# A change to a kernel

A Trainium2 kernel in raw Bass. Each change is traced through the code before it is run; then its result is given, and at the end why.

## The inputs

From the reference program:

~~~python
D_MODEL = 1024
BATCH = 1
SEQ = 128
DEPTH = 2
DEC_BATCH = 1
DEC_SEQ = 256
PAST_LEN = 128
GRID_W = 64
ROPE_BASE = 10000.0
N_HEADS = 8
N_KV_HEADS = 2
GROUPS = N_HEADS // N_KV_HEADS
HEAD_DIM = 64
WINDOW = 128
BLOCK = 128
Q_DIM = N_HEADS * HEAD_DIM
KV_DIM = N_KV_HEADS * HEAD_DIM
POOL_SIZES = (2, 4, 8, 16)
N_POOL_GROUPS = len(POOL_SIZES)
POOL_DIM = D_MODEL // 2
POOL_GROUP_DIM = POOL_DIM // N_POOL_GROUPS
IN_DIM = Q_DIM + 2 * KV_DIM + POOL_DIM
MIX_OUT = Q_DIM + POOL_DIM
CONV_DIM = D_MODEL
CONV_WIDTH = 31
N_KEYS = 128
N_EXPERTS = N_KEYS * N_KEYS
PEER_HEADS = 8
PEER_QDIM = 256
PEER_HALF = PEER_QDIM // 2
PEER_TOPK = 16
PEER_CHUNK = 128
N_ATTN_LAYERS = (DEPTH + 1) // 2
N_CONV_LAYERS = DEPTH // 2
EPS = 1e-6
NEG = -1e30
kernel_name = "hybrid_prefix_diffusion_step"
_drawn_inputs = setup_inputs
def setup_inputs(seed: int = 0) -> dict:
    key = jax.random.key(seed)
    ks = iter(jax.random.split(key, 40))
    nrm = lambda shape, s=1.0: jax.random.normal(next(ks), shape, jnp.float32) * s
    D = D_MODEL
    L, LA, LC = DEPTH, N_ATTN_LAYERS, N_CONV_LAYERS
    return {
        'x_prompt': nrm((BATCH, SEQ, D)),
        'x_sample': nrm((DEC_BATCH, DEC_SEQ, D)),
        'c': nrm((DEC_BATCH, D)),
        'cache_k': nrm((DEC_BATCH, LA, PAST_LEN, N_KV_HEADS, HEAD_DIM)),
        'cache_v': nrm((DEC_BATCH, LA, PAST_LEN, N_KV_HEADS, HEAD_DIM)),
        'c_ctx': nrm((D,)),
        'mod_w': nrm((L, D, 6 * D), 0.5 * D ** -0.5),
        'mod_b': nrm((L, 6 * D), 0.02),
        'norm_mix_g': 1.0 + nrm((L, D), 0.1),
        'norm_ffn_g': 1.0 + nrm((L, D), 0.1),
        'w_in': nrm((LA, D, IN_DIM), D ** -0.5),
        'attn_sink': nrm((LA, N_HEADS)),
        'w_pool': nrm((LA, N_POOL_GROUPS, POOL_GROUP_DIM, POOL_GROUP_DIM), POOL_GROUP_DIM ** -0.5),
        'pool_scale': 1.0 + nrm((LA, POOL_DIM), 0.1),
        'w_out': nrm((LA, MIX_OUT, D), MIX_OUT ** -0.5),
        'conv_w1': nrm((LC, D, 2 * CONV_DIM), D ** -0.5),
        'conv_b1': nrm((LC, 2 * CONV_DIM), 0.02),
        'conv_dw': nrm((LC, CONV_WIDTH, CONV_DIM), CONV_WIDTH ** -0.5),
        'conv_dw_b': nrm((LC, CONV_DIM), 0.02),
        'conv_ln_g': 1.0 + nrm((LC, CONV_DIM), 0.1),
        'conv_ln_b': nrm((LC, CONV_DIM), 0.02),
        'conv_w2': nrm((LC, CONV_DIM, D), CONV_DIM ** -0.5),
        'conv_b2': nrm((LC, D), 0.02),
        'peer_wq': nrm((L, D, PEER_HEADS * PEER_QDIM), D ** -0.5),
        'peer_keys': nrm((L, PEER_HEADS, 2, N_KEYS, PEER_HALF), PEER_HALF ** -0.5),
        'peer_u': nrm((L, N_EXPERTS, D), D ** -0.5),
        'peer_v': nrm((L, N_EXPERTS, D), 1.0),
        'final_norm_g': 1.0 + nrm((D,), 0.1),
    }
def setup_inputs(seed=0):
    import zlib
    import numpy as np
    out = dict(_drawn_inputs(seed))
    spreads = {}
    factors = {'attn_sink': 6.1,
     'conv_b1': 4.651,
     'conv_dw_b': 3.775,
     'conv_ln_b': 4.989,
     'conv_b2': 3.75}
    for name, (base, spread) in spreads.items():
        noise = np.random.default_rng([zlib.crc32(name.encode()), seed]).standard_normal(out[name].shape)
        drawn = base * np.exp(spread * noise) if base else spread * noise
        out[name] = __import__('jax').numpy.asarray(drawn.astype(out[name].dtype))
    for name, factor in factors.items():
        out[name] = (out[name] * factor).astype(out[name].dtype)
    return out
~~~

## The kernel

This version passes the check below. Parts that the changes do not touch are left out, as marked.

~~~python
from contextlib import ExitStack
import concourse.bass as bass
from concourse import mybir
import numpy as np
ALU = mybir.AluOpType
ACT = mybir.ActivationFunctionType
AX = mybir.AxisListType
F32 = mybir.dt.float32
F32R = mybir.dt.float32r
BF16 = mybir.dt.bfloat16
U32 = mybir.dt.uint32
P = 128
D = 1024
KC = D // P
CTX = 128
LAT = 256
T = CTX + LAT
NT = T // P
# ... lines 19 to 21 left out
GRID_W = 64
HEAD_DIM = 64
N_HEADS = 8
PAIRS = N_HEADS // 2
SCALE = HEAD_DIM ** -0.5
WINDOW = 128
PAST = 128
POOL_SIZES = (2, 4, 8, 16)
NG = len(POOL_SIZES)
PAD = max(POOL_SIZES) // 2
POOL_W = PAD + CTX + PAD + LAT + PAD
CONV_WIDTH = 31
CPAD = CONV_WIDTH // 2
CONV_IN = CPAD + CTX + CPAD + LAT + CPAD
CONV_OUT = CONV_IN - 2 * CPAD
CONV_DVE = 6
N_KEYS = 128
PEER_HEADS = 8
HS = 2 * PEER_HEADS
TOPK = 16
LOWEST = -3.0e38
TOK = 4
# ... lines 44 to 50 stand in the diff
SETS = CHUNK // TOK
WORK = 16600
RING = 4
LEAD = 2
MOD_BLOCKS = DEPTH * 6 * KC
MSLOTS = 4
# ... lines 57 to 61 left out
M0, R0 = {}, {}
_m = _r = 0
for _name, _count in SEGMENTS:
    M0[_name], R0[_name] = _m, _r
# ... lines 66 to 71 stand in the diff
        return
    engine.wait_ge(semaphore, count)
def rounds(engine, count, body, peel=False):
# ... lines 75 to 78 left out
def constants():
# ... lines 80 to 82 left out
    rows = (t // GRID_W).astype(np.float32)[None, :] * freqs[:, None]
    cols = (t % GRID_W).astype(np.float32)[None, :] * freqs[:, None]
    ang = np.concatenate([rows, rows, cols, cols, rows, rows, cols, cols], 0).astype(np.float32)
    turn = np.zeros((P, P), np.float32)
# ... lines 87 to 95 left out
    inv = np.zeros((P, NG, T), np.float32)
# ... lines 97 to 105 left out
def build(nc, io):
    ctx = ExitStack()
    with ctx:
        def sb(name, shape, dt=F32):
            return ctx.enter_context(nc.sbuf_tensor(name, shape, dt))
        def sem(name):
            return ctx.enter_context(nc.semaphore(name))
        x = sb("x", [P, KC, T])
        hf = sb("hf", [P, KC, T])
        h_hi = sb("h_hi", [P, KC, T], F32R)
        h_lo = sb("h_lo", [P, KC, T], F32R)
        raw = sb("raw", [P, RING, D])
        w_hi = sb("w_hi", [P, RING, D], F32R)
        w_lo = sb("w_lo", [P, RING, D], F32R)
# ... lines 120 to 129 left out
        sink = sb("sink", [P, N_HEADS])
        pool_scale = sb("pool_scale", [P, NG])
# ... lines 132 to 135 left out
        turn = sb("turn", [P, P])
# ... lines 137 to 139 left out
        iota16 = sb("iota16", [P, TOPK])
        stat = sb("stat", [P, 4, CONV_OUT])
        work = sb("work", [P, WORK])
        ps = ctx.enter_context(nc.psum_tensor("ps", [P, 8, 512], F32))
        PROJ = 0
        ACC = 2
# ... lines 146 to 152 left out
        def region(*shape, at=None):
            if at is not None:
                place[0] = at
            n = int(np.prod(shape))
            v = work[:, place[0]:place[0] + n]
            place[0] += n
            assert place[0] <= WORK, place[0]
            names = "abcd"[:len(shape)]
            return v if len(shape) == 1 else v.rearrange(
                f"p ({' '.join(names)}) -> p {' '.join(names)}", **dict(zip(names, shape)))
# ... lines 163 to 165 left out
        inv = region(NG, T)
        w_pool = region(NG, P)
        cache_k = region(PAST)
        cache_v = region(P)
        qk = region(5, T)
        turned = region(5, LAT)
        v_nat = region(NT, P)
        u_pad = region(NG, POOL_W)
# ... lines 174 to 180 stand in the diff
        conv = region(KC, CONV_OUT)
        conv_sq = region(KC, CONV_OUT)
        glu = region(2, 2, T)
        odd = region(2, CONV_OUT)
        stage = region(2, N_KEYS, CHUNK, at=0)
# ... lines 186 to 195 stand in the diff
        col_key = region(2, T)
# ... lines 197 to 204 stand in the diff
        small_loaded = sem("small_loaded")
        keys_loaded = sem("keys_loaded")
        first_loaded = sem("first_loaded")
        c_loaded = sem("c_loaded")
        mod_raw = [sem(f"mod_raw{j}") for j in range(MSLOTS)]
        raw_ready = [sem(f"raw_ready{j}") for j in range(RING)]
# ... lines 211 to 218 left out
        lo_ready = sem("lo_ready")
        block_done = sem("block_done")
        proj_taken = sem("proj_taken")
# ... lines 222 to 227 left out
        operand_ready = sem("operand_ready")
        dve_order = sem("dve_order")
        act_order = sem("act_order")
        turn_done = sem("turn_done")
        roped = sem("roped")
        logits_done = sem("logits_done")
        max_ready = sem("max_ready")
        exp_ready = sem("exp_ready")
        logits_read = sem("logits_read")
        p_ready = sem("p_ready")
        pt_done = sem("pt_done")
# ... lines 239 to 246 stand in the diff
        gelu_done = sem("gelu_done")
        a_stored = [sem(f"a_stored{j}") for j in range(4)]
        top_ready = sem("top_ready")
# ... lines 250 to 284 left out
        small = [
            (sink[:, :], io["sink"]), (pool_scale[:, :], io["pool_scale"]),
            (b1[:, :], io["b1"]), (dw[:, :, :], io["dw"]), (cvecs[:, :, :], io["cvecs"]),
            (turn[:, :], io["c_turn"]), (ident[:, :], io["c_ident"]), (cos, io["c_cos"]), (sin, io["c_sin"]),
            (mask, io["c_mask"]), (inv, io["c_inv"]), (w_pool, io["w_pool"]), (cache_k, io["cache_k"]),
            (cache_v, io["cache_v"]),
# ... lines 291 to 293 left out
        def _(sp):
# ... lines 295 to 400 left out
            for k in range(0, KC, 2):
                sp.wait_ge(out_ready, k + 2)
                sp.dma_start(io["y"][:, k:k + 2], hf[:, k:k + 2, :]).then_inc(out_stored, 16)
# ... lines 404 to 406 left out
        def _(pool):
            nc.gpsimd.iota(iota_b[:, :], pattern=[[1, P]], base=0, channel_multiplier=0,
                           allow_small_or_imprecise_dtypes=True).then_inc(iota_ready, 1)
            nc.gpsimd.iota(iota16[:, :], pattern=[[1, TOPK]], base=0, channel_multiplier=0,
                           allow_small_or_imprecise_dtypes=True).then_inc(iota_ready, 1)
            def low(m, j):
# ... lines 413 to 422 stand in the diff
            order = [0]
            def settle(ins):
                order[0] += 1
                ins.then_inc(act_order, 1)
                act.wait_ge(act_order, order[0])
            def high(i, step, m, wait_free=True):
                count = i * (16 * step // RING) + 16 * (m // RING + 1)
                act.wait_ge(raw_ready[m % RING], count)
                if wait_free:
                    act.wait_ge(block_done, i * step + (m - RING + 1))
                nc.scalar.activation(w_hi[:, m % RING, :], raw[:, m % RING, :], ACT.Copy).then_inc(hi_ready, 1)
            def ahead(i, step, m):
                if m + LEAD < BLOCKS:
                    high(i, step, m + LEAD, wait_free=m + LEAD >= RING)
            def projected(i, step, m):
                act.wait_ge(block_done, i * step + (m + 1))
# ... lines 439 to 461 left out
            def high_operand(k):
                nc.scalar.activation(h_hi[:, k, :], hf[:, k, :], ACT.Copy).then_inc(hi_part, 1)
            def gated(name, layer, part):
                m0 = M0[name]
                act.wait_ge(mod_ready, [MOD_EARLY - 2 * KC, MOD_BLOCKS][layer] // MSLOTS)
                with act.Fori(0, 2) as i:
                    for j in range(4):
                        ahead(i, 4, m0 + j)
                        projected(i, 4, m0 + j)
                        for g, start, n in SEGS:
# ... lines 472 to 474 left out
                            last = nc.scalar.activation(
                                hf[:, bass.ds(k, 1), start:start + n],
                                ps[:, PROJ + (R0[name] + j) % 2, start:start + n].unsqueeze(1), ACT.Identity,
                                scale=mod[:, col, g:g + 1].rearrange("p a b -> p (a b)"), bias=bias)
                        last.then_inc(proj_taken, 1)
            def attention():
                act.wait_ge(small_loaded, 16 * len(small))
                for c in range(10):
# ... lines 483 to 486 left out
                    src = ps[:, PROJ + (R0["in"] + c) % 2, :]
                    if c < 5:
                        last = nc.scalar.activation(qk[:, c, :], src[:, 0:T], ACT.Copy)
                    elif c < 9:
                        for g, start, n in SEGS:
                            at = PAD * (g + 1) + start
                            last = nc.scalar.activation(u_pad[:, c - 5, at:at + n], src[:, start:start + n], ACT.Copy)
                    else:
                        last = nc.scalar.activation(v_nat.rearrange("p n d -> p (n d)"), src[:, 0:T], ACT.Copy)
                    last.then_inc(proj_taken, 1)
                act.wait_ge(proj_taken, R0["in"] + 10)
                act.dma_start(io["state_k"], qk[:, 4, 0:CTX]).then_inc(state_out, 16)
# ... lines 499 to 536 stand in the diff
                    for j in range(4):
                        ahead(i, 4, M0["w1"] + j)
                        projected(i, 4, M0["w1"] + j)
                        src = ps[:, PROJ + (R0["w1"] + j) % 2, 0:T]
                        s = j // 2
                        if j % 2 == 0:
                            since(act, glu_out, i * 2)
                            nc.scalar.activation(glu[:, s, 0, :], src, ACT.Sigmoid,
                                                 bias=b1[:, bass.ds(i * 2 + (KC + s), 1)]).then_inc(proj_taken, 1)
                        else:
                            nc.scalar.activation(glu[:, s, 1, :], src, ACT.Identity,
                                                 bias=b1[:, bass.ds(i * 2 + s, 1)]).then_inc(proj_taken, 1)
                rounds(act, 4, gates, peel=True)
                for c in range(KC - CONV_DVE):
                    for j in range(CONV_WIDTH):
# ... lines 552 to 555 left out
                        nc.scalar.activation(diag[:, j, :], ident[:, :], ACT.Copy,
                                             scale=dw[:, CONV_DVE + c, j:j + 1]).then_inc(diag_ready, 1)
# ... lines 558 to 575 left out
            def scores(layer):
# ... lines 577 to 581 left out
                def queries(i):
# ... lines 583 to 589 left out
                    def take(j):
                        act.wait_ge(s_done, i * 4 + (layer * HS + j + 1))
                        nc.scalar.activation(
                            s_all[:, :, bass.ds(i * 4 + j, 1), :].rearrange("p n a k -> p n (a k)"),
                            ps[:, ACC + j, 0:T].rearrange("p (n k) -> p n k", n=NT), ACT.Copy).then_inc(s_taken, 1)
# ... lines 595 to 603 left out
            def gelu(layer, i, step, m, r, count):
# ... lines 605 to 607 left out
                nc.scalar.activation(ga[:, j, :], ps[:, PROJ + r % 2, 0:T], ACT.Gelu).then_inc(proj_taken, 1)
                act.wait_ge(proj_taken, i * step + (r + 1))
                act.dma_start(one(a_dram, i * step + count), ga[:, j, :]).then_inc(a_stored[j], 16)
            def experts(layer):
                m0, r0 = M0[f"u{layer}"], R0[f"u{layer}"]
                def plain(i, first=0, count=4):
                    for j in range(first, first + count):
# ... lines 615 to 621 stand in the diff
                    for j in range(2 * SETS):
                        b = UBLOCKS + j
                        ahead(i, 2 * SETS, m0 + b)
                        gelu(layer, i, 2 * SETS, m0 + b, r0 + b, b)
# ... lines 626 to 630 left out
                        nc.scalar.activation(
                            stage[:, s, :, tok:tok + TOK].rearrange("p k t -> p t k"),
                            ps[:, ACC + j % HOTS, :].rearrange("p (t k) -> p t k", k=N_KEYS), ACT.Copy).then_inc(g_taken, 1)
# ... lines 634 to 666 left out
        def _(dve):
            order = [0]
            def settle(ins):
                order[0] += 1
                ins.then_inc(dve_order, 1)
                dve.wait_ge(dve_order, order[0])
# ... lines 673 to 675 left out
            def broad(ap, shape, *axes):
                for a in axes:
                    ap = ap.unsqueeze(a)
                return ap.broadcast_to(shape)
# ... lines 680 to 745 left out
                def low(k):
                    parts[0] += 1
                    dve.wait_ge(hi_part, parts[0])
                    for g, start, count in SEGS:
                        cols = slice(start, start + count)
                        last = stt(h_lo[:, k, cols], hf[:, k, cols], mod_col(layer, 3 * which, k, g),
                                   h_hi[:, k, cols].bitcast(F32), ALU.add, ALU.subtract)
                    last.then_inc(operand_ready, 1)
                pipelined(scaled, low)
            def low_operand(k):
                parts[0] += 1
                dve.wait_ge(hi_part, parts[0])
                tt(h_lo[:, k, :], hf[:, k, :], h_hi[:, k, :].bitcast(F32), ALU.subtract).then_inc(operand_ready, 1)
            def square(k):
                tt(hf[:, k, :], x[:, k, :], x[:, k, :], ALU.mult).then_inc(sq_ready, 1)
            def residual(name):
                for k in range(KC):
                    dve.wait_ge(proj_taken, R0[name] + k + 1)
                    settle(tt(x[:, k, :], x[:, k, :], hf[:, k, :], ALU.add))
                    square(k)
            def attention():
                with dve.Fori(MOD_FIRST // MSLOTS, (MOD_EARLY - 8) // MSLOTS) as i:
                    mod_four(i)
                dve.wait_ge(small_loaded, 16 * len(small))
                dve.wait_ge(turn_done, 1)
                rot = ps[:, ACC:ACC + 3, :].rearrange("p a b -> p (a b)")[:, 0:5 * LAT].rearrange(
                    "p (c t) -> p c t", c=5)
# ... lines 773 to 793 stand in the diff
                    dve.wait_ge(logits_done, n + 1)
                    if n >= 2:
                        dve.wait_ge(pt_done, n - 1)
                    bank = ACC + 2 * b
                    ts(logits[:, b, 0:CTX], ps[:, bank, 0:CTX], SCALE, None, ALU.mult)
                    stt(logits[:, b, CTX:CTX + T], ps[:, bank, CTX:CTX + T], SCALE, mask[:, 0, :], ALU.mult, ALU.add)
                    stt(logits[:, b, CTX + T:CTX + 2 * T], ps[:, bank + 1, 0:T], SCALE, mask[:, 1, :],
                        ALU.mult, ALU.add).then_inc(logits_read, 1)
                    dve.wait_ge(logits_read, n + 1)
# ... lines 803 to 806 left out
                    ts(sm[:, b, 1, :], sm[:, b, 1, :], -1.0, None, ALU.mult).then_inc(max_ready, 1)
                def back(n):
                    b = n % 2
                    dve.wait_ge(exp_ready, n + 1)
# ... lines 811 to 813 left out
                    for piece, width in enumerate((CTX, T, T)):
                        part = logits[:, b, start:start + width]
                        last = ts(part, part, sm[:, b, 4, piece:piece + 1], None, ALU.mult)
                        start += width
                    last.then_inc(p_ready, 1)
                front(0)
# ... lines 820 to 828 stand in the diff
                mod_scales([1])
                residual("out")
            def convolution():
                def product(i, s):
                    dve.wait_ge(proj_taken, i * 4 + (R0["w1"] + 2 * s + 2))
                    for g, start, n in SEGS:
                        at = CPAD * (g + 1) + start
# ... lines 836 to 838 left out
                def taps(k, first, end):
                    if first == 0:
                        dve.wait_ge(glu_out, k + 1)
                    for j in range(first, end):
                        src = a_pad[:, bass.ds(k, 1), j:j + CONV_OUT]
# ... lines 844 to 872 left out
                for k in range(KC):
                    tt(conv[:, k, :], conv[:, k, :], stat[:, 0, :], ALU.subtract).then_inc(centred, 1)
                dve.wait_ge(mean_done, 2)
                scale_of(ACC + 1, CONV_OUT)
                def scaled(k):
                    tt(conv[:, k, :], conv[:, k, :], stat[:, 2, :], ALU.mult).then_inc(z_ready, 1)
                pipelined(scaled, low_operand)
                residual("w2")
# ... lines 881 to 886 stand in the diff
                    for t, c in each:
                        last = nc.vector.max(vals[:, t, c, 0:8], s_all[:, t, c, :])
# ... lines 889 to 895 left out
                    for t, c in each:
                        last = nc.vector.max(vals[:, t, c, 8:16], s_all[:, t, c, :])
                    settle(last)
# ... lines 899 to 946 stand in the diff
                settle(nc.vector.tensor_reduce(gsum[:, 0, :], e, AX.X, ALU.add))
                settle(nc.vector.reciprocal(gsum[:, 1, :], gsum[:, 0, :]))
                tt(e, e, broad(gsum[:, 1, :], [P, NT * PEER_HEADS, TOPK], 2), ALU.mult).then_inc(sel_ready, 1)
# ... lines 950 to 973 left out
            def sweep(layer):
# ... lines 975 to 1005 left out
                for k in range(KC):
                    if k < KC - 1:
                        dve.wait_ge(y_done, layer * (KC - 1) + k + 1)
                    else:
                        dve.wait_ge(block_done, M0[f"v{layer}"] + N_KEYS)
                    for g, start, n in SEGS:
                        cols = slice(start, start + n)
# ... lines 1013 to 1025 left out
            normalise(2 * DEPTH)
        @block.tensor
        def _(pe):
# ... lines 1029 to 1052 stand in the diff
                    pe.wait_ge(sq_ready, n * KC + k + 1)
# ... lines 1054 to 1081 stand in the diff
                    if n >= 2:
                        pe.wait_ge(logits_read, n - 1)
                    bank = ACC + 2 * (n % 2)
                    mm(ps[:, bank, 0:CTX], qk[rows, c, 0:CTX], qk[rows, 4, 0:CTX], start=True, stop=True)
                    for b in range(2):
                        out = ps[:, bank, CTX:CTX + T] if b == 0 else ps[:, bank + 1, 0:T]
                        q = qk[rows, c, CTX + b * P:CTX + (b + 1) * P]
# ... lines 1089 to 1097 stand in the diff
                    flat = ps[:, 6:8, :].rearrange("p a b -> p (a b)")
                    for s in range(7):
# ... lines 1100 to 1127 stand in the diff
                    k = CONV_DVE + c
                    pe.wait_ge(glu_out, k + 1)
                    for j in range(CONV_WIDTH):
# ... lines 1131 to 1148 left out
            def scores(layer):
                m0, r0 = M0[f"wq{layer}"], R0[f"wq{layer}"]
                pe.wait_ge(keys_loaded, 16 * (layer + 1))
                def queries(i):
                    def score(j):
                        pe.wait_ge(proj_taken, i * 4 + (r0 + j + 1))
                        if j == 0:
                            since(pe, s_taken, i * 4 + layer * HS)
                        for t in range(NT):
                            last = mm(ps[:, ACC + j, t * P:(t + 1) * P], ga[:, j, t * P:(t + 1) * P],
# ... lines 1159 to 1165 stand in the diff
                    score(3)
                rounds(pe, HS // 4, queries, peel=True)
            def experts(layer):
                m0, r0 = M0[f"u{layer}"], R0[f"u{layer}"]
# ... lines 1170 to 1177 stand in the diff
                        last = nc.tensor.transpose(ps[:, ACC + a, t * P:(t + 1) * P], sel[:, s, t, :], ident[:, :])
                last.then_inc(cols_done, 1)
                def with_table(i):
# ... lines 1181 to 1227 left out
        rows, cols = w.shape
# ... lines 1229 to 1231 left out
    heads = [h for c in range(PAIRS) for h in (c, c + PAIRS)]
# ... lines 1233 to 1245 left out
        "sink": np.tile(i["attn_sink"][0][None, :], (P, 1)),
# ... lines 1247 to 1271 left out
    for n, shape in OUTS.items():
# ... lines 1273 to 1280 left out
~~~

## The check

Each version is built for the chip and then run in the instruction-level simulator with its race detector on. The run must end, and the outputs must be finite and agree with the reference within bounds. A version can fail by a data race, a semaphore race, a deadlock, NaN or inf, wrong values, a read of memory that it has not written, or a refusal by the build. The simulator fills memory that was never written with NaN and refuses most reads of bytes that still belong to an earlier tile. The race detector takes semaphore waits and drains, with what follows from them, as order. Queue order serves between TensorE's matmuls and transposes, except in the row-tile case below; on another engine it does not order a compute instruction's write after an earlier compute instruction's read, whatever the distance. It also counts as data races, when nothing orders them, two engines on one PSUM bank and 32-partition quadrant, reads included; two matmuls from different row tiles of one tiling mode into one bank and quadrant; and two Pool instructions in which different Q7 cores both read or both write the same 16 partitions, the cores being counted from each operand's start partition. A wait on an engine's compute instruction covers its earlier compute instructions. Most reads of SBUF or PSUM bytes last written under another tensor's name are refused, padding included.

## Change 1, to the kernel above

~~~diff
--- before.py
+++ after.py
@@ -44,7 +44,7 @@
 CHUNK = 32
 NCHUNK = T // CHUNK
 GBLOCKS = T // TOK
-TAIL = 2
+TAIL = 4
 UBLOCKS = N_KEYS - GBLOCKS - TAIL
 QUAD = 4
 HOTS = 4
@@ -66,6 +66,7 @@
     _m += _count
     _r += 0 if _name[0] == "v" else _count
 BLOCKS = _m
+AHEAD = 10 + LEAD
 SEGS = ((0, 0, CTX), (1, CTX, LAT))
 def since(engine, semaphore, count):
     if isinstance(count, int) and count <= 0:
@@ -174,7 +175,8 @@
         sum_a = region(NG, POOL_W)
         sum_b = region(NG, POOL_W)
         logits = region(2, CTX + 2 * (PAST + LAT))
-        p_t = region(CTX + 2 * (PAST + LAT))
+        p_t0 = region(CTX + 2 * (PAST + LAT))
+        p_t = (p_t0, turned.rearrange("p c t -> p (c t)")[:, 0:CTX + 2 * (PAST + LAT)])
         sm = region(2, 5, 3)
         pooled = region(NG, T)
         a_pad = region(KC, CONV_IN, at=0)
@@ -186,10 +188,10 @@
         s_all = region(NT, HS, N_KEYS, at=0)
         vals = region(NT, HS, TOPK)
         key_us = region(NT, HS, TOPK)
-        key_f = region(HS, TOPK)
-        pos_u = region(3, P)
-        pos_f = region(2, P)
-        top = region(P)
+        key_f = region(HS // 2, TOPK)
+        pos_u = region(3, P // 2)
+        pos_f = region(2, P // 2)
+        top = region(P // 2)
         after_topk = place[0]
         sel = region(4, NT, P, at=max(after_topk, 2 * N_KEYS * CHUNK))
         gsum = region(2, NT * PEER_HEADS)
@@ -197,8 +199,8 @@
         col_g = region(3, T)
         col_b = region(T // 2).bitcast(BF16)
         after_cols = place[0]
-        cand = hf[:, :, :].rearrange("p k t -> p (k t)")[:, 0:PEER_HEADS * TOPK * TOPK].rearrange(
-            "p (h a b) -> p h a b", h=PEER_HEADS, a=TOPK)
+        cand = hf[:, :, :].rearrange("p k t -> p (k t)")[:, 0:PEER_HEADS // 2 * TOPK * TOPK].rearrange(
+            "p (h a b) -> p h a b", a=TOPK, b=TOPK)
         g_in = region(2, NCHUNK, QUAD * CHUNK, at=after_cols)
         wf = region(2, T)
         a_in = region(4, T, at=2 * N_KEYS * CHUNK)
@@ -239,8 +241,10 @@
         pt_copied = sem("pt_copied")
         att_done = sem("att_done")
         att_taken = sem("att_taken")
+        window_done = sem("window_done")
         pooled_ready = sem("pooled_ready")
         mixed_done = sem("mixed_done")
+        mixed_taken = sem("mixed_taken")
         state_out = sem("state_out")
         s_done = sem("s_done")
         s_taken = sem("s_taken")
@@ -413,10 +417,36 @@
                 pool.wait_ge(hi_ready, m + 1)
                 nc.gpsimd.tensor_tensor(w_lo[:, j % RING, :], raw[:, j % RING, :],
                                         w_hi[:, j % RING, :].bitcast(F32), ALU.subtract).then_inc(lo_ready, 1)
-            with pool.Fori(0, BLOCKS // 8) as i:
+            for m in range(AHEAD):
+                low(m, m)
+            pool.wait_ge(small_loaded, 16 * len(small))
+            pool.wait_ge(proj_taken, R0["in"] + 9)
+            steps = [0]
+            def settle(ins):
+                steps[0] += 1
+                ins.then_inc(window_done, 1)
+                pool.wait_ge(window_done, steps[0])
+            tt = nc.gpsimd.tensor_tensor
+            src, dst = u_pad, sum_a
+            for g, w in enumerate(POOL_SIZES):
+                half = w // 2
+                back, fore = (1, 0) if w == 2 else (half // 2, half // 2)
+                settle(tt(dst[:, g:NG, half:POOL_W - half + 1], src[:, g:NG, half - back:POOL_W - half + 1 - back],
+                          src[:, g:NG, half + fore:POOL_W - half + 1 + fore], ALU.add))
+                for s, start, n in SEGS:
+                    at = PAD * (s + 1) + start
+                    last = tt(pooled[:, g, start:start + n], dst[:, g, at:at + n], inv[:, g, start:start + n], ALU.mult)
+                settle(last)
+                for s, start, n in SEGS:
+                    at = PAD * (s + 1) + start
+                    last = tt(pooled[:, g, start:start + n], pooled[:, g, start:start + n],
+                              u_pad[:, g, at:at + n], ALU.subtract)
+                last.then_inc(pooled_ready, 1)
+                src, dst = dst, (sum_b if dst is sum_a else sum_a)
+            with pool.Fori(0, (BLOCKS - AHEAD) // 8) as i:
                 for j in range(8):
-                    low(i * 8 + j, j)
-            for m in range(BLOCKS // 8 * 8, BLOCKS):
+                    low(i * 8 + (AHEAD + j), j)
+            for m in range((BLOCKS - AHEAD) // 8 * 8 + AHEAD, BLOCKS):
                 low(m, m)
         @block.scalar
         def _(act):
@@ -499,38 +529,43 @@
                 act.dma_start(io["state_v"], v_nat[:, 0, :]).then_inc(state_out, 16)
                 def transposed(n):
                     act.wait_ge(pt_done, n + 1)
-                    if n >= 1:
-                        act.wait_ge(att_done, n)
-                    nc.scalar.activation(p_t, ps[:, 6:8, :].rearrange("p a b -> p (a b)")[:, 0:CTX + 2 * T],
+                    if n >= 2:
+                        act.wait_ge(att_done, n - 1)
+                    nc.scalar.activation(p_t[n % 2], ps[:, 6:8, :].rearrange("p a b -> p (a b)")[:, 0:CTX + 2 * T],
                                          ACT.Copy).then_inc(pt_copied, 1)
                 def pair(c):
                     act.wait_ge(att_done, 2 * c + 2)
                     nc.scalar.activation(hf[:, c, :], ps[:, PROJ + c % 2, 0:T], ACT.Copy).then_inc(att_taken, 1)
                     act.wait_ge(att_taken, c + 1)
                     high_operand(c)
-                for n in range(N_HEADS):
-                    b = n % 2
-                    head = n // 2 + PAIRS * (n % 2)
-                    act.wait_ge(max_ready, n + 1)
-                    start = 0
-                    for piece, width in enumerate((CTX, T, T)):
-                        part = logits[:, b, start:start + width]
-                        nc.scalar.activation(part, part, ACT.Exp, bias=sm[:, b, 1, piece:piece + 1],
-                                             accum_out=sm[:, b, 2, piece:piece + 1])
-                        start += width
-                    nc.scalar.activation(sm[:, b, 3, :], sm[:, b, 1, :], ACT.Exp,
-                                         bias=sink[:, head:head + 1]).then_inc(exp_ready, 1)
+                def mixed(g):
+                    act.wait_ge(mixed_done, g + 1)
+                    nc.scalar.activation(hf[:, PAIRS + g, :], ps[:, PROJ + 1, 0:T], ACT.Identity,
+                                         scale=pool_scale[:, g:g + 1]).then_inc(mixed_taken, 1)
+                    act.wait_ge(mixed_taken, g + 1)
+                    high_operand(PAIRS + g)
+                for n in range(N_HEADS + 1):
+                    if n < N_HEADS:
+                        b = n % 2
+                        head = n // 2 + PAIRS * (n % 2)
+                        act.wait_ge(max_ready, n + 1)
+                        start = 0
+                        for piece, width in enumerate((CTX, T, T)):
+                            part = logits[:, b, start:start + width]
+                            nc.scalar.activation(part, part, ACT.Exp, bias=sm[:, b, 1, piece:piece + 1],
+                                                 accum_out=sm[:, b, 2, piece:piece + 1])
+                            start += width
+                        nc.scalar.activation(sm[:, b, 3, :], sm[:, b, 1, :], ACT.Exp,
+                                             bias=sink[:, head:head + 1]).then_inc(exp_ready, 1)
+                    if n - 1 in (1, 2):
+                        mixed(2 * (n - 2))
                     if n >= 1:
                         transposed(n - 1)
-                        if n % 2 == 0:
-                            pair(n // 2 - 1)
-                transposed(N_HEADS - 1)
+                    if n - 1 in (1, 2):
+                        mixed(2 * (n - 2) + 1)
+                    if n >= 4 and n % 2 == 0:
+                        pair(n // 2 - 2)
                 pair(PAIRS - 1)
-                for g in range(NG):
-                    act.wait_ge(mixed_done, g + 1)
-                    settle(nc.scalar.activation(hf[:, PAIRS + g, :], ps[:, ACC + g, 0:T], ACT.Identity,
-                                                scale=pool_scale[:, g:g + 1]))
-                    high_operand(PAIRS + g)
                 gated("out", 0, 2)
             def convolution():
                 def gates(i):
@@ -615,7 +650,6 @@
                         ahead(i, 4, m0 + j)
                         gelu(layer, i, 4, m0 + j, r0 + j, j)
                 rounds(act, UBLOCKS // 4, plain, peel=layer == 0)
-                plain(0, UBLOCKS // 4 * 4, UBLOCKS % 4)
                 act.wait_ge(top_ready, layer + 1)
                 nc.scalar.activation(sel[:, 3], sel[:, 0], ACT.Exp).then_inc(exp_done, 1)
                 def with_table(i):
@@ -773,21 +807,6 @@
                 tt(turned, rot, broad(sin, [P, 5, LAT], 1), ALU.mult)
                 settle(tt(qk[:, :, CTX:T], qk[:, :, CTX:T], broad(cos, [P, 5, LAT], 1), ALU.mult))
                 tt(qk[:, :, CTX:T], qk[:, :, CTX:T], turned, ALU.add).then_inc(roped, 1)
-                dve.wait_ge(proj_taken, R0["in"] + 9)
-                src, dst = u_pad, sum_a
-                lo = 0
-                for g, w in enumerate(POOL_SIZES):
-                    half = w // 2
-                    back, fore = (1, 0) if w == 2 else (half // 2, half // 2)
-                    settle(tt(dst[:, g:NG, half:POOL_W - half + 1], src[:, g:NG, half - back:POOL_W - half + 1 - back],
-                              src[:, g:NG, half + fore:POOL_W - half + 1 + fore], ALU.add))
-                    for s, start, n in SEGS:
-                        at = PAD * (s + 1) + start
-                        settle(tt(pooled[:, g, start:start + n], dst[:, g, at:at + n], inv[:, g, start:start + n], ALU.mult))
-                        last = tt(pooled[:, g, start:start + n], pooled[:, g, start:start + n],
-                                  u_pad[:, g, at:at + n], ALU.subtract)
-                    last.then_inc(pooled_ready, 1)
-                    src, dst = dst, (sum_b if dst is sum_a else sum_a)
                 def front(n):
                     b = n % 2
                     head = n // 2 + PAIRS * (n % 2)
@@ -820,9 +839,14 @@
                 for n in range(1, N_HEADS):
                     front(n)
                     back(n - 1)
+                    if n == 4:
+                        for g in range(NG):
+                            low_operand(PAIRS + g)
+                    if n >= 5 and n % 2:
+                        low_operand((n - 5) // 2)
                 back(N_HEADS - 1)
-                for k in range(KC):
-                    low_operand(k)
+                low_operand(PAIRS - 2)
+                low_operand(PAIRS - 1)
                 with dve.Fori((MOD_EARLY - 8) // MSLOTS, MOD_EARLY // MSLOTS) as i:
                     mod_four(i)
                 dve.wait_ge(mod_ready, MOD_EARLY // MSLOTS)
@@ -881,6 +905,52 @@
             def top_keys(layer):
                 dve.wait_ge(iota_ready, 2)
                 key_u = key_us.bitcast(U32)
+                half = PEER_HEADS // 2
+                def candidates(part):
+                    shape = [P, half, TOPK, TOPK]
+                    heads = slice(part * half, (part + 1) * half)
+                    chosen = slice(part * half * TOPK, (part + 1) * half * TOPK)
+                    iota = iota16[:, :].unsqueeze(1).unsqueeze(1).broadcast_to(shape)
+                    pos = pos_u.bitcast(U32)
+                    flat = cand.rearrange("p h a b -> p h (a b)")
+                    for t in range(NT):
+                        nc.vector.tensor_copy(key_f, key_u[:, t, 2 * part * half:2 * (part + 1) * half])
+                        pairs = vals[:, t].rearrange("p (h s) k -> p h s k", s=2)[:, heads]
+                        settle(tt(cand, broad(pairs[:, :, 0, :], shape, 3), broad(pairs[:, :, 1, :], shape, 2), ALU.add))
+                        low = [slice(h * TOPK, h * TOPK + 8) for h in range(half)]
+                        high = [slice(h * TOPK + 8, (h + 1) * TOPK) for h in range(half)]
+                        for h in range(half):
+                            last = nc.vector.max(top[:, low[h]], flat[:, h, :])
+                        settle(last)
+                        for h in range(half):
+                            last = nc.vector.max_index(pos[:, 0, low[h]], top[:, low[h]], flat[:, h, :])
+                        settle(last)
+                        for h in range(half):
+                            last = nc.vector.match_replace(flat[:, h, :], top[:, low[h]], flat[:, h, :], LOWEST)
+                        settle(last)
+                        for h in range(half):
+                            last = nc.vector.max(top[:, high[h]], flat[:, h, :])
+                        settle(last)
+                        for h in range(half):
+                            last = nc.vector.max_index(pos[:, 0, high[h]], top[:, high[h]], flat[:, h, :])
+                        settle(last)
+                        ts(pos[:, 1, :], pos[:, 0, :], 4, None, ALU.logical_shift_right)
+                        settle(ts(pos[:, 2, :], pos[:, 0, :], TOPK - 1, None, ALU.bitwise_and))
+                        settle(nc.vector.tensor_copy(pos_f, pos[:, 1:3, :]))
+                        keys_of = key_f.rearrange("p (h s) k -> p h s k", s=2)
+                        hot = cand
+                        for side in range(2):
+                            rank = pos_f[:, side, :].rearrange("p (h k) -> p h k", h=half)
+                            settle(tt(hot, broad(rank, shape, 3), iota, ALU.is_equal))
+                            settle(tt(hot, hot, broad(keys_of[:, :, side, :], shape, 2), ALU.mult))
+                            settle(nc.vector.tensor_reduce(
+                                sel[:, 1 + side, t, chosen].rearrange("p (h k) -> p h k", h=half), hot, AX.X, ALU.add))
+                        best = top.rearrange("p (h k) -> p h k", h=half)
+                        last = tt(sel[:, 0, t, chosen].rearrange("p (h k) -> p h k", h=half), best,
+                                  best[:, :, 0:1].broadcast_to([P, half, TOPK]), ALU.subtract)
+                        if t < NT - 1:
+                            settle(last)
+                    return last
                 for q in range(HS // 4):
                     dve.wait_ge(s_taken, layer * HS + 4 * (q + 1))
                     each = [(t, c) for t in range(NT) for c in range(4 * q, 4 * q + 4)]
@@ -899,48 +969,9 @@
                     for t, c in each:
                         last = nc.vector.max_index(key_u[:, t, c, 8:16], vals[:, t, c, 8:16], s_all[:, t, c, :])
                     settle(last)
-                for t in range(NT):
-                    val = vals[:, t]
-                    nc.vector.tensor_copy(key_f, key_u[:, t])
-                    pairs = val.rearrange("p (h s) k -> p h s k", s=2)
-                    shape = [P, PEER_HEADS, TOPK, TOPK]
-                    settle(tt(cand, broad(pairs[:, :, 0, :], shape, 3), broad(pairs[:, :, 1, :], shape, 2), ALU.add))
-                    pos = pos_u.bitcast(U32)
-                    flat = cand.rearrange("p h a b -> p h (a b)")
-                    for h in range(PEER_HEADS):
-                        last = nc.vector.max(top[:, h * TOPK:h * TOPK + 8], flat[:, h, :])
-                    settle(last)
-                    for h in range(PEER_HEADS):
-                        last = nc.vector.max_index(pos[:, 0, h * TOPK:h * TOPK + 8], top[:, h * TOPK:h * TOPK + 8],
-                                                   flat[:, h, :])
-                    settle(last)
-                    for h in range(PEER_HEADS):
-                        last = nc.vector.match_replace(flat[:, h, :], top[:, h * TOPK:h * TOPK + 8], flat[:, h, :], LOWEST)
-                    settle(last)
-                    for h in range(PEER_HEADS):
-                        last = nc.vector.max(top[:, h * TOPK + 8:(h + 1) * TOPK], flat[:, h, :])
-                    settle(last)
-                    for h in range(PEER_HEADS):
-                        last = nc.vector.max_index(pos[:, 0, h * TOPK + 8:(h + 1) * TOPK],
-                                                   top[:, h * TOPK + 8:(h + 1) * TOPK], flat[:, h, :])
-                    settle(last)
-                    ts(pos[:, 1, :], pos[:, 0, :], 4, None, ALU.logical_shift_right)
-                    settle(ts(pos[:, 2, :], pos[:, 0, :], TOPK - 1, None, ALU.bitwise_and))
-                    settle(nc.vector.tensor_copy(pos_f, pos[:, 1:3, :]))
-                    keys_of = key_f.rearrange("p (h s) k -> p h s k", s=2)
-                    hot = cand
-                    for side in range(2):
-                        rank = pos_f[:, side, :].rearrange("p (h k) -> p h k", h=PEER_HEADS)
-                        iota = iota16[:, :].unsqueeze(1).unsqueeze(1).broadcast_to(shape)
-                        settle(tt(hot, broad(rank, shape, 3), iota, ALU.is_equal))
-                        settle(tt(hot, hot, broad(keys_of[:, :, side, :], shape, 2), ALU.mult))
-                        settle(nc.vector.tensor_reduce(sel[:, 1 + side, t, :].rearrange("p (h k) -> p h k", h=PEER_HEADS),
-                                                       hot, AX.X, ALU.add))
-                    best = top.rearrange("p (h k) -> p h k", h=PEER_HEADS)
-                    last = tt(sel[:, 0, t, :].rearrange("p (h k) -> p h k", h=PEER_HEADS), best,
-                              best[:, :, 0:1].broadcast_to([P, PEER_HEADS, TOPK]), ALU.subtract)
-                    if t < NT - 1:
-                        settle(last)
+                    if q == 1:
+                        settle(candidates(0))
+                last = candidates(1)
                 last.then_inc(top_ready, 1)
                 dve.wait_ge(exp_done, layer + 1)
                 e = sel[:, 3].rearrange("p n (h k) -> p (n h) k", k=TOPK)
@@ -1029,24 +1060,25 @@
             mm = nc.tensor.matmul
             pe.wait_ge(consts_ready, 1)
             operands = [0]
-            def project(i, step, m, r, fresh=False):
+            def project(i, step, m, r, fresh=()):
                 pe.wait_ge(lo_ready, i * step + (m + 1))
                 if r >= 2:
                     pe.wait_ge(proj_taken, i * step + (r - 1))
                 out, s = ps[:, PROJ + r % 2, 0:T], m % RING
-                for k in range(KC):
+                for n, k in enumerate(fresh or range(KC)):
                     if fresh:
                         operands[0] += 1
                         pe.wait_ge(operand_ready, operands[0])
                     cols = slice(k * P, (k + 1) * P)
-                    mm(out, w_hi[:, s, cols], h_hi[:, k, :], start=k == 0, stop=False)
+                    mm(out, w_hi[:, s, cols], h_hi[:, k, :], start=n == 0, stop=False)
                     mm(out, w_hi[:, s, cols], h_lo[:, k, :], start=False, stop=False)
-                    last = mm(out, w_lo[:, s, cols], h_hi[:, k, :], start=False, stop=k == KC - 1)
+                    last = mm(out, w_lo[:, s, cols], h_hi[:, k, :], start=False, stop=n == KC - 1)
                 last.then_inc(block_done, 1)
-            def blocks(name):
+            def blocks(name, chunks=range(KC)):
                 def four(i):
                     for j in range(4):
-                        project(i, 4, M0[name] + j, R0[name] + j, fresh=isinstance(i, int) and i + j == 0)
+                        first = isinstance(i, int) and i + j == 0
+                        project(i, 4, M0[name] + j, R0[name] + j, fresh=chunks if first else ())
                 rounds(pe, dict(SEGMENTS)[name] // 4, four, peel=True)
             def column_sums(n):
                 for k in range(KC):
@@ -1054,28 +1086,6 @@
                     last = mm(ps[:, ACC, 0:T], ones[:, :], hf[:, k, :], start=k == 0, stop=k == KC - 1)
                 last.then_inc(stat_ready, 1)
             def attention():
-                for c in range(9):
-                    project(0, 0, M0["in"] + c, R0["in"] + c, fresh=c == 0)
-                m, r = M0["in"] + 9, R0["in"] + 9
-                pe.wait_ge(lo_ready, m + 1)
-                pe.wait_ge(proj_taken, r - 1)
-                for t in range(NT):
-                    out = ps[:, PROJ + r % 2, t * P:(t + 1) * P]
-                    rows = slice(t * P, (t + 1) * P)
-                    for k in range(KC):
-                        cols = slice(k * P, (k + 1) * P)
-                        mm(out, h_hi[:, k, rows], w_hi[:, m % RING, cols], start=k == 0, stop=False)
-                        mm(out, h_hi[:, k, rows], w_lo[:, m % RING, cols], start=False, stop=False)
-                        last = mm(out, h_lo[:, k, rows], w_hi[:, m % RING, cols], start=False, stop=k == KC - 1)
-                last.then_inc(block_done, 1)
-                pe.wait_ge(small_loaded, 16 * len(small))
-                pe.wait_ge(proj_taken, R0["in"] + 5)
-                for c in range(5):
-                    last = mm(ps[:, ACC + c // 2, (c % 2) * LAT:(c % 2 + 1) * LAT], turn[:, :], qk[:, c, CTX:T],
-                              start=True, stop=True)
-                last.then_inc(turn_done, 1)
-                pe.wait_ge(proj_taken, R0["in"] + 10)
-                pe.wait_ge(roped, 1)
                 def scores_of(n):
                     c, kv = n // 2, n % 2
                     rows = slice(HEAD_DIM * kv, HEAD_DIM * (kv + 1))
@@ -1089,9 +1099,30 @@
                         mm(out[:, 0:PAST], q, cache_k[rows, :], start=True, stop=True)
                         last = mm(out[:, PAST:], q, qk[rows, 4, CTX:T], start=True, stop=True)
                     last.then_inc(logits_done, 1)
-                def values_of(n):
-                    c, kv = n // 2, n % 2
-                    rows = slice(HEAD_DIM * kv, HEAD_DIM * (kv + 1))
+                for c in range(9):
+                    project(0, 0, M0["in"] + c, R0["in"] + c, fresh=range(KC) if c == 0 else ())
+                    if c == 5:
+                        pe.wait_ge(small_loaded, 16 * len(small))
+                        pe.wait_ge(proj_taken, R0["in"] + 5)
+                        for q in range(5):
+                            last = mm(ps[:, ACC + q // 2, (q % 2) * LAT:(q % 2 + 1) * LAT], turn[:, :],
+                                      qk[:, q, CTX:T], start=True, stop=True)
+                        last.then_inc(turn_done, 1)
+                pe.wait_ge(roped, 1)
+                scores_of(0)
+                m, r = M0["in"] + 9, R0["in"] + 9
+                pe.wait_ge(lo_ready, m + 1)
+                pe.wait_ge(proj_taken, r - 1)
+                for t in range(NT):
+                    out = ps[:, PROJ + r % 2, t * P:(t + 1) * P]
+                    rows = slice(t * P, (t + 1) * P)
+                    for k in range(KC):
+                        cols = slice(k * P, (k + 1) * P)
+                        mm(out, h_hi[:, k, rows], w_hi[:, m % RING, cols], start=k == 0, stop=False)
+                        mm(out, h_hi[:, k, rows], w_lo[:, m % RING, cols], start=False, stop=False)
+                        last = mm(out, h_lo[:, k, rows], w_hi[:, m % RING, cols], start=False, stop=k == KC - 1)
+                last.then_inc(block_done, 1)
+                def transposes_of(n):
                     pe.wait_ge(p_ready, n + 1)
                     if n >= 1:
                         pe.wait_ge(pt_copied, n)
@@ -1100,28 +1131,40 @@
                         last = nc.tensor.transpose(flat[:, s * P:(s + 1) * P], logits[:, n % 2, s * P:(s + 1) * P],
                                                    ident[:, :])
                     last.then_inc(pt_done, 1)
+                def values_of(n):
+                    c, kv = n // 2, n % 2
+                    rows = slice(HEAD_DIM * kv, HEAD_DIM * (kv + 1))
                     pe.wait_ge(pt_copied, n + 1)
                     if kv == 0 and c >= 2:
                         pe.wait_ge(att_taken, c - 1)
+                    if n == 2:
+                        pe.wait_ge(mixed_taken, NG)
                     lat = (cache_v[:, rows], v_nat[:, 1, rows], v_nat[:, 2, rows])
                     s = 0
                     for piece, vs in enumerate(((v_nat[:, 0, rows],), lat, lat)):
                         for a, v in enumerate(vs):
-                            last = mm(ps[rows, PROJ + c % 2, piece * P:(piece + 1) * P], v, p_t[:, s * P:(s + 1) * P],
-                                      start=a == 0, stop=a == len(vs) - 1)
+                            last = mm(ps[rows, PROJ + c % 2, piece * P:(piece + 1) * P], v,
+                                      p_t[n % 2][:, s * P:(s + 1) * P], start=a == 0, stop=a == len(vs) - 1)
                             s += 1
                     last.then_inc(att_done, 1)
-                scores_of(0)
-                for n in range(1, N_HEADS):
-                    scores_of(n)
-                    values_of(n - 1)
+                def mix(g):
+                    pe.wait_ge(pooled_ready, g + 1)
+                    if g >= 1:
+                        pe.wait_ge(mixed_taken, g)
+                    mm(ps[:, PROJ + 1, 0:T], w_pool[:, g, :], pooled[:, g, :], start=True, stop=True).then_inc(mixed_done, 1)
+                pe.wait_ge(proj_taken, R0["in"] + 10)
+                for n in range(N_HEADS):
+                    if n in (1, 2):
+                        mix(2 * (n - 1))
+                    if n + 1 < N_HEADS:
+                        scores_of(n + 1)
+                    transposes_of(n)
+                    if n in (1, 2):
+                        mix(2 * (n - 1) + 1)
+                    if n >= 1:
+                        values_of(n - 1)
                 values_of(N_HEADS - 1)
-                pe.wait_ge(logits_read, N_HEADS)
-                for g in range(NG):
-                    pe.wait_ge(pooled_ready, g + 1)
-                    mm(ps[:, ACC + g, 0:T], w_pool[:, g, :], pooled[:, g, :],
-                       start=True, stop=True).then_inc(mixed_done, 1)
-                blocks("out")
+                blocks("out", [*range(PAIRS, KC), *range(PAIRS)])
             def convolution():
                 blocks("w1")
                 for c in range(KC - CONV_DVE):
@@ -1159,7 +1202,7 @@
                                       keys[:, bass.ds(i * 4 + j, 1), :].rearrange("p a k -> p (a k)"),
                                       start=True, stop=True)
                         last.then_inc(s_done, 1)
-                    project(i, 4, m0, r0, fresh=isinstance(i, int) and i == 0)
+                    project(i, 4, m0, r0, fresh=range(KC) if isinstance(i, int) and i == 0 else ())
                     for j in range(1, 4):
                         project(i, 4, m0 + j, r0 + j)
                         score(j - 1)
@@ -1170,8 +1213,6 @@
                 with pe.Fori(0, UBLOCKS // 4) as i:
                     for j in range(4):
                         project(i, 4, m0 + j, r0 + j)
-                for j in range(UBLOCKS // 4 * 4, UBLOCKS):
-                    project(0, 0, m0 + j, r0 + j)
                 pe.wait_ge(sel_ready, layer + 1)
                 for a, s in enumerate((1, 2, 3)):
                     for t in range(NT):
~~~

### Trace

1. The hunks in order.
 - `TAIL` 2→4, so `UBLOCKS` becomes 28.
 - `AHEAD = 12`.
 - `p_t` becomes a pair; the second half aliases `turned`.
 - Top-k buffers `key_f`, `pos_u`, `pos_f`, `top` and `cand` are halved, so `sel` moves.
 - New semaphores `window_done` and `mixed_taken`.
 - Pool takes over the window sums (`u_pad`, `sum_a`, `sum_b`, `pooled`).
 - ACT: `mixed` moves between heads and reads bank PROJ+1; `pair` is delayed by one head pair; the `plain` remainder is removed.
 - DVE: the window code is removed, `low_operand` is reordered, `candidates(part)` runs twice.
 - PE: `fresh` becomes a chunk list, the turn and `scores_of(0)` move earlier, transposes and values are split, mix goes to PROJ+1, `blocks("out")` uses chunk order 4..7,0..3, the tail loop is removed.

2. `UBLOCKS`: GBLOCKS = 384/4 = 96, so 128-96-4 = 28 = 7*4. The removed remainders on ACT and PE had 28 % 4 = 0 blocks to do. The code that runs the final TAIL blocks is left out.

3. Pool ring: `low(i * 8 + (AHEAD + j), j)` uses slot j%4. 12 % 4 = 0, so slot (12+j)%4 = j%4 agrees. First trip m=12..19, and the rest starts at (BLOCKS-12)//8*8+12. Could Pool stall in the first twelve? `low(11)` needs hi_ready 12, which comes from `ahead` at c=9 on ACT, whose `high(11)` needs block_done 8. PE reaches that before anything that needs `pooled_ready`. No cycle.

4. Pool window, hazards. Trip g=0: the sum into sum_a settles, the multiplies settle, the subtraction increments `pooled_ready`. Trip g=1 reads sum_a and writes sum_b, settled. Trip g=2 rewrites sum_a, whose readers (the g=0 multiply and the g=1 sum) are both covered by waits on `window_done`. Operands are all fp32 SBUF, start at partition 0, and no PSUM is touched. `u_pad` interiors come under `proj_taken` R0+9 and `inv` under `small_loaded`. The writer of the zero padding is left out.

5. `p_t[1]` covers 128+768 = 896 of 1280 elements of `turned`. The last DVE read of `turned` is the `roped` instruction; ACT writes p_t[1] after pt_done 2, which follows it through PE's wait on `roped`. For n=2, `transposed(2)` overwrites p_t[0] after `att_done` 1. That closes the double buffer.

6. Top-k space: s_all 6144, +768+768 = 7680, +128+192+128+64 = 8192. `sel` sits at max(8192, 8192), just past `stage`. It ends at 9728, and every later region moves down by 512. Part 0 at q==1 uses columns 0..7, which is heads 0..3, whose keys have been found and settled. `cand` is 4*256 = 1024 elements of `hf`; the normalise step's DVE `low` waited for the last `hi_part`, and intervening settles cover DVE's own reads. Between t trips `settle(last)` protects `top` and `key_f`. After part 0 a settle also stands. The middle lines of ACT's `queries` are left out.

7. Early turn and scores: the turn writes banks 2, 3 and 4; `scores_of(0)` writes 2 and 3 after `roped`, which covers DVE's reads of `rot`. scores(1) uses banks 4 and 5. Row tile kv always equals n%2, so each score bank pair keeps one row tile.

8. Deadlock check of the head loop. PE n=1: mix(0), scores(2), T(1), mix(1), values(0). ACT n=2: exp 2, mixed(0), transposed(1), mixed(1). T(1) needs p_ready 2, given by back(1) after front(2), which needs logits_done 3 and pt_done 1; both are earlier. mix(1) needs mixed_taken 1, given before ACT waits on pt_done 2, already issued. PE n=2 and ACT n=3 repeat this. Middle: DVE n=4 does front(4), back(3), then waits for mixed(3), which needs no later DVE work. Last: ACT n=8 does transposed(7) with att_done 6, pair(2), then pair(3) with att_done 8. No cycle is found.

9. Operand order: ACT raises `hi_part` for chunks 4,5,6,7, then 0,1,2,3. DVE lows run 4..7 at n=4, 0 at n=5, 1 at n=7, then 2 and 3. PE consumes `[*range(PAIRS, KC), *range(PAIRS)]`. All three agree, and `start=n == 0` and `stop=n == KC - 1` bracket the group.

10. Banks 0 and 1 inside the loop. mix(0) writes bank 1 after proj_taken R0+10. values(2) writes bank 1 after `mixed_taken` 4. values(4) writes bank 0 after att_taken 1 and values(6) bank 1 after att_taken 2. These close. Which reader of bank 0 comes last? values(4) and values(5) fill bank 0 for c=2, and pair(2) reads it.

11. Where does pair(2) stand now? `if n >= 4 and n % 2 == 0: pair(n // 2 - 2)` gives pair(2) at n=8, after `transposed(7)`. Formerly `pair(n // 2 - 1)` gave it at n=6, before `transposed(N_HEADS - 1)`, so PE's wait for pt_copied 8 covered it. Now pt_copied 8 comes before pair(2) on ACT.

12. What does PE wait on between values(7) and the first matmul of `blocks("out")`? values(7) waits pt_copied 8; its kv is 1, so there is no `att_taken` wait. Taking "in" as the first segment with 10 blocks (as `AHEAD = 10 + LEAD` implies), block r=10 uses bank PROJ+0. It waits `lo_ready` 11, posted by Pool in its first twelve, and `proj_taken` r-1 = 9, satisfied before the heads began. Then `pe.wait_ge(operand_ready, operands[0])` for the first chunk, which is chunk 4. That operand was posted by DVE around n=4, from mixed(0). Chunks 5, 6, 7, 0 and 1 are likewise independent of pair(2). Only the seventh chunk in the list, chunk 2, depends on pair(2).

13. So `mm(out, ..., start=True)` into `ps[:, 0, 0:T]` has no wait that follows ACT's read `hf[:, 2, :] <- ps[:, PROJ + 0, 0:T]`. PE writes and ACT reads the same bank and all four quadrants, unordered. The largest semaphore seen by PE from ACT there is pt_copied 8, which precedes the read, and att_taken 2, which is pair(1). The PSUM page states that such an overlap is a collision, not a stall. If PE wins, chunk 2 of the attention result is also wrong.

14. Block r=11 in bank 1: it comes after block 10, whose last chunk 3 waits for pair(3), the last reader of bank 1. That bank closes; only bank 0 stays open.

15. Weighing: the space, top-k, Pool window and deadlock questions close on the printed lines. One missing order remains, certain on every schedule as a matter of semaphores: the first output-projection matmuls against ACT's pair(2) read of bank 0. The forecast is that the race detector reports a PSUM race there, ahead of any value comparison.

Verdict before the run: it fails with a data race (chance of passing: 5 in 100).

### Result

The version failed with a data race.

~~~text
PsumBankConflict: PSUM bank conflict (core 0): PE WRITE(ps) and the earlier Activation READ(ps) both use PSUM bank 0, partitions 0-31, and nothing orders them: the earlier instruction is Activation instruction #99 and engine PE is only synchronized with Activation instructions through #98.
Prior Instruction I-1296 : ACT Activation wait:S[att_done]>=6 out=[dt.float32@hf_set+768:[[3072, 128], [1, 384]]] in=[dt.float32@ps_set:[[4096, 128], [1, 384]], 0, 1, 0] func=ActivationFunctionType.Copy  update:S[att_taken]++1
Current Instruction I-12300 :  PE Matmult wait:S[operand_ready]>=9 out=[dt.float32@ps_set:[[4096, 128], [1, 384]]] in=[dt.float32r@h_hi_set+1536:[[3072, 128], [1, 384]], dt.float32r@w_hi_set+2560:[[4096, 128], [1, 128]]] start_tensor_calc=True stop_tensor_calc=False tile_size=(128, 128) tile_position=(0, 0) 
~~~

## Trying a fix

Steps 11 to 13 found this. Activation #99 is pair(2), reading bank 0 into hf chunk 2 (offset 768) under att_done 6. PE's wait, operand_ready 9, covers chunk 4 only. PE needs att_taken 3, which is PAIRS - 1, before blocks("out").

~~~diff
--- before.py
+++ after.py
@@ -1165,4 +1165,5 @@
                         values_of(n - 1)
                 values_of(N_HEADS - 1)
+                pe.wait_ge(att_taken, PAIRS - 1)
                 blocks("out", [*range(PAIRS, KC), *range(PAIRS)])
             def convolution():
~~~

The new wait follows pair(2), so the read of bank 0 precedes the first output matmul. Pair(2) needs only att_done 6, and transposed(7) before it needs pt_done 8 and att_done 6, all issued earlier by PE, so no cycle arises. Bank 1 stays covered by chunk 3. What remains is a fault the stop hid, likeliest in the left-out tail or top-k code, where the layout and TAIL moved. Chance of passing: 82 in 100.

The patched version passed the check.

The pass confirms the cure in the simulator, though the patched version was not run on a chip. `pe.wait_ge(att_taken, PAIRS - 1)` supplies exactly the missing order and closes no cycle. It gives up only starting block 10 on chunks 4 to 7, 0 and 1 before bank 0 has been read, which was the race itself. The forecast's guess at a hidden fault in left-out lines was not borne out.

## Why change 1 failed

The deciding rule is in the check and on the Trainium skill's PSUM page: two engines on one bank and quadrant need an order. In the first kernel `pair(2)` preceded `transposed(7)`, so PE's wait for `pt_copied` 8 covered its read. By the PSUM page, an overlap on a chip raises `PSUM_COLLISION` and can corrupt the read. Even without overlap, an early PE write would replace the attention values (not run).

The trace in hindsight. The forecast before the first run was right. Steps 11 to 13 decided it and hold.

Step 6 is false in "every later region moves down by 512": `a_in = region(4, T, at=2 * N_KEYS * CHUNK)` stays at 8192.

Step 2 (the TAIL blocks), step 4 (the padding of `u_pad`) and step 6 (ACT's `queries`) left doors open on unprinted lines, so step 15 goes too far in saying that the space, top-k and Pool window questions close on the printed lines. The patched version's pass settles them for the simulator only. Step 12 took "in" as the first segment; the message's `w_hi` offset 2560 = 2*1024 + 512 fits block 10 in slot 2. No second fault appeared.

To carry over. When a PSUM evacuation is moved later on its engine, or a consumer's first operands are reordered, find for another engine's next access to that bank and its quadrants a wait that follows the moved read, directly or through other waits; an earlier copy's semaphore may have been the only cover.
